# A change to a kernel

A Trainium2 kernel in raw Bass. Each change is traced through the code before it is run; then its result is given, and at the end why.

## The inputs

From the reference program:

~~~python
D_MODEL = 1024
BATCH = 1
SEQ = 512
DEPTH = 1
D_MIX = D_MODEL
GLA_HEADS = 4
GLA_DV = D_MIX // 2 // GLA_HEADS
GLA_DK = GLA_DV // 2
GLA_LOWRANK = 16
GLA_TAU = 16.0
GLA_CHUNK = 64
SWA_HEADS = 8
SWA_KV_HEADS = 2
SWA_HD = (D_MIX - GLA_HEADS * GLA_DV) // SWA_HEADS
SWA_WINDOW = 128
D_FF = 2816
CONV_K = 3
EPS = 1e-6
GLA_Q = GLA_HEADS * GLA_DK
GLA_K = GLA_HEADS * GLA_DK
GLA_V = GLA_HEADS * GLA_DV
GLA_R = GLA_HEADS * GLA_DV
SWA_Q = SWA_HEADS * SWA_HD
SWA_K = SWA_KV_HEADS * SWA_HD
SWA_V = SWA_KV_HEADS * SWA_HD
SPLITS = (GLA_Q, GLA_K, GLA_V, GLA_R, GLA_LOWRANK, SWA_Q, SWA_K, SWA_V)
P_IN = sum(SPLITS)
DEPTH_2 = 2
HEAD_DIM = 64
FOX_HEADS = 8
NSA_HEADS = 8
NSA_KV_GROUPS = 2
NSA_GROUP_SIZE = NSA_HEADS // NSA_KV_GROUPS
CMP_BLOCK = 32
CMP_STRIDE = 16
SLC_BLOCK = 64
N_SELECT = 16
WINDOW = 512
Q_BLOCK = 128
POOL_WINDOWS = (2, 4, 8, 16)
POOL_GROUP = D_MODEL // len(POOL_WINDOWS)
FFN_HIDDEN = -(-8 * D_MODEL // (3 * 256)) * 256
RMS_EPS = 1e-6
BIG = 1e30
def setup_inputs(seed=0):
    out = dict(first_inputs(seed))
    for name, value in second_inputs(seed + 1).items():
        if name != "x":
            out[name + "_2"] = value
    return out
def setup_inputs(seed=0):
    import zlib
    import numpy as np
    out = dict(_drawn_inputs(seed))
    spreads = {}
    factors = {'b_alpha': 2.935,
     'gla_norm': 5.276,
     'q_norm': 8.0,
     'k_norm': 8.0,
     'sinks': 33.816,
     'ffn_norm': 3.578,
     'conv_b': 3.412,
     'nsa_cmp_pe_2': 6.157,
     'pool_scale_2': 3.695}
    for name, (base, spread) in spreads.items():
        noise = np.random.default_rng([zlib.crc32(name.encode()), seed]).standard_normal(out[name].shape)
        drawn = base * np.exp(spread * noise) if base else spread * noise
        out[name] = __import__('jax').numpy.asarray(drawn.astype(out[name].dtype))
    for name, factor in factors.items():
        out[name] = (out[name] * factor).astype(out[name].dtype)
    return out
~~~

## The kernel

This version passes the check below. Parts that the changes do not touch are left out, as marked.

~~~python
import numpy as np
import concourse.bass as bass
from concourse import mybir
from contextlib import ExitStack
P = 128
S = 512
D = 1024
KD = D // P
FF = 2816
KF = FF // P
WU = 8
EPS = 1e-6
# ... lines 13 to 22 left out
RAW, SPL = 4, 2
PHASES = [("in_a", 19), ("out_a", 8), ("up_a", 44), ("down_a", 22), ("in_b", 23), ("out_b", 8),
          ("up_b0", 44), ("down_b0", 22), ("pool", 2), ("up_b1", 44), ("down_b1", 22)]
FIRST, COUNT, ORDER = {}, {}, [p[0] for p in PHASES]
_n = 0
for _name, _c in PHASES:
    FIRST[_name], COUNT[_name] = _n, _c
# ... lines 30 to 37 left out
def raw_loaded(n):
    return 16 * sum(LOADS[n % RAW:n + 1:RAW])
# ... lines 40 to 79 left out
def build(nc, xT, vecs, conv, sinks, w_alpha2, pe, cmp_w1, cmp_w2, weights, yT, flow=FLOW):
# ... lines 81 to 86 left out
    with ctx:
# ... lines 88 to 91 left out
        raw = [sb(f"raw{i}", [P, WU * P]) for i in range(RAW)]
# ... lines 93 to 201 left out
        raw_ready = [sem(f"raw_ready{i}") for i in range(RAW)]
        hi_done, lo_done, unit_done = sem("hi_done"), sem("lo_done"), sem("unit_done")
# ... lines 204 to 289 left out
        def raw_of(n):
            return raw[n % RAW][:, :].rearrange("p (k c) -> p k c", c=S // 2) if n == POOL_1 else raw[n % RAW][:, :]
        def whigh(n):
            if n == 2:
                return oh[:, 0:WU * P]
            if n == POOL_1:
                return map_pieces(alo, 8)
            if n in KEPT:
                return hhi[:, KEPT[n] * WU * P:KEPT[n] * WU * P + WU * P]
            return ahi[:, (16 + 2 * EXTRA[n]) * S:(18 + 2 * EXTRA[n]) * S] if n in EXTRA else whi[n % SPL][:, :]
        def wlow(n):
            if n == 2:
                return ol[:, 0:WU * P]
            if n == POOL_1:
                return map_pieces(alo, 12)
            if n in KEPT:
                return hlo[:, KEPT[n] * WU * P:KEPT[n] * WU * P + WU * P]
            return alo[:, (16 + 2 * EXTRA[n]) * S:(18 + 2 * EXTRA[n]) * S] if n in EXTRA else wlo[n % SPL][:, :]
# ... lines 308 to 446 left out
        def _(sp):
# ... lines 448 to 453 left out
            def head_pair(t, n):
                first, c = SOURCE["q"] + 2 * (t % 2), HD * (t // 2)
                sp.dma_start(raw[n % RAW][:, :].rearrange("p (j a c) -> p j a c", a=2, c=HD),
                             weights["in_b"][first:first + 2, :, :].rearrange("a p (j c) -> p j a c", c=P)
                             [:, :, :, c:c + HD]).then_inc(raw_ready[n % RAW], 16)
            def source(p, u):
                return SOURCE[UNITS_B[u]] if p == "in_b" else SOURCE_A[UNITS_A[u]] if p == "in_a" else u
            for p in names:
                n0 = FIRST[p]
                def load(u, i, p=p, n0=n0):
                    n = n0 + u
                    if n >= RAW:
                        sp.wait_ge(lo_done, n - RAW + 1 + 4 * i)
                    if p == "in_b" and UNITS_B[u][0] == "q":
                        head_pair(int(UNITS_B[u][1]), n)
                    else:
                        for first, end, t, c in pieces(p, source(p, u)):
                            sp.dma_start(raw[n % RAW][:, first * P:end * P],
                                         weights[p][bass.ds(t + 4 * i, 1), :, c * P:(c + end - first) * P]
                                         .rearrange("a p c -> (a p) c")).then_inc(raw_ready[n % RAW], 16)
# ... lines 474 to 492 left out
        def _(pool):
# ... lines 494 to 520 left out
            fill(select(distA[:, :], [[-1, 2 * P]], P, 1, ALU.is_ge, BIG))
            select(distA[:, :], [[1, 2 * P]], -1, -1, ALU.is_ge, BIG).then_inc(const_a, 1)
            if "in_a" in names:
                for k in range(1, len(PAIRS_A) + 1):
                    w = P * min(PAIRS_A[k - 1][1] + 1, 2)
                    pool.wait_ge(A["rec"], k)
                    for s in (2 * k - 2, 2 * k - 1):
                        part = pA[:, s % 6, 2 * P - w:2 * P]
                        pool.tensor_scalar(part, part, fcA[:, s:s + 1], invc[:, 0:1], ALU.mult, ALU.mult
                                           ).then_inc(A["scaled"], 1)
            if has_b:
                pool.wait_ge(unit_done, mix_unit + 1)
                for half in range(2):
                    rows = slice(HD * half, HD * half + HD)
                    for kv in range(2):
                        pool.dma_start(cw1[rows, kv, :].rearrange("p (l h) -> p l h", h=HD),
                                       cmp_w1[kv].rearrange("d (l a h) -> d a l h", a=2, h=HD)[:, half]).then_inc(ld_cmp, 16)
                        pool.dma_start(cw2[rows, kv * HD:kv * HD + HD], cmp_w2[kv]).then_inc(ld_cmp, 16)
                        pool.dma_start(cpe[rows, kv * 32:kv * 32 + 32], pe[kv]).then_inc(ld_cmp, 16)
                for buf in (kca[:, :, :], kcb[:, :, :], vcs[:, :, :, :], csr[:, :]):
                    fill(pool.memset(buf.bitcast(f32), 0.0))
                fill(pool.memset(gluv[:, :, :, :], 0.0))
                fill(pool.memset(triang[:, :], 0.0))
                fill(select(triang[:, :], [[-1, P]], 0, 1, ALU.is_ge, -1e32))
                fill(pool.iota(distB[:, :], [[8, S]], -8 * (S - P), -8, allow_small_or_imprecise_dtypes=True))
                fill(select(distB[:, :], [[-1, S]], S - P, 1, ALU.is_ge, -8 * BIG))
                dc = distC[:, :].rearrange("p (b n) -> p b n", n=32)
                pat = [[P, NB], [-16, 32]]
                fill(pool.iota(dc, pat, -31, 1, allow_small_or_imprecise_dtypes=True))
                fill(select(dc, pat, -31, 1, ALU.is_ge, BIG))
                fill(pool.memset(dc[:, :, NCMP:32], BIG))
                fill(pool.memset(seen[:, :], 1.0))
                select(seen[:, :], [[0, 32]], -31, 1, ALU.is_ge, 0.0).then_inc(const_b, 1)
                def over_keys(v):
                    return v.rearrange("p (g n) -> p g n", n=1).broadcast_to([P, 8, 32])
                pg = pc[:, :, :].rearrange("p h (b n) -> p (h b) n", n=32)
                pool.wait_ge(B["gate"], 3)
                for k in range(STEPS_B):
                    for s in (2 * k - 2, 2 * k - 1) if 0 <= k - 1 < NPAIR else []:
                        kind, t, hh, b = item(s)
                        w = P * (b + 1)
                        pool.wait_ge(B["fac"], k)
                        if kind == "fox":
                            pool.tensor_scalar(ptile(s)[:, 0:w], ptile(s)[:, 0:w], fcB[:, s:s + 1], invc[:, 0:1],
                                               ALU.mult, ALU.mult).then_inc(B["scaled"], 1)
                        else:
                            c = HD * b + 32 + 3 * (2 * t + hh) + (1 if kind == "slc" else 2)
                            pool.tensor_scalar(ptile(s)[:, 0:w], ptile(s)[:, 0:w], fcB[:, s:s + 1], gates[:, c:c + 1],
                                               ALU.mult, ALU.mult).then_inc(B["scaled"], 1)
                    for t in range(4):
                        if k == nsa_at(t) + 1:
                            pool.wait_ge(B["cmp"], 5 * t + 1)
                            pool.tensor_tensor(pg, pg, over_keys(cst[:, 0:8]), ALU.subtract).then_inc(B["cmp_pool"], 1)
                        if k == nsa_at(t) + 3:
                            pool.wait_ge(B["cmp"], 5 * t + 5)
                            pool.tensor_tensor(pg, pg, over_keys(cst[:, 8:16]), ALU.mult).then_inc(B["cmp_pool"], 1)
                    for u in finished_at("in_b", k - 1) if k else []:
                        n = mix_unit + u + 2
                        pool.wait_ge(hi_done, n + 1)
                        pool.wait_ge(lo_done, n)
                        pool.tensor_tensor(wlo[n % SPL][:, :], raw[n % RAW][:, :], whi[n % SPL][:, :].bitcast(f32),
                                           ALU.subtract).then_inc(lo_done, 1)
            def lower(e):
                base = H_BASE[e]
                for m in range(KD):
                    pool.wait_ge(h_hi, base + m + 1)
                    pool.wait_ge(hx_ready, 8 * RAMP.index(e) + m + 1)
                    pool.tensor_tensor(tile(hlo, m), hx[:, m % 2, :], tile(hhi, m).bitcast(f32), ALU.subtract
                                       ).then_inc(h_lo, 1)
            if "up_b0" in names:
                lower(4)
            if "pool" in names:
                pool.wait_ge(unit_done, FIRST["down_b0"] + 1)
                for g in range(NPOOL):
                    w = 2 << g
                    pair = band[:, 2 * g:2 * g + 2, :]
                    fill(pool.memset(pair, 1.0 / w))
                    fill(pool.tensor_copy(band[:, 2 * g + 1, 0:w - 1], invc[:, 0:w - 1]))
                    fill(select(pair, [[0, 2], [-1, P + MAXW]], w - 1, 1, ALU.is_ge, 0.0))
                fill(select(band[:, :, :], [[0, 2 * NPOOL], [1, P + MAXW]], 0, -1, ALU.is_ge, 0.0))
# ... lines 601 to 606 stand in the diff
                for half in range(2):
                    for m in ON_POOL:
                        pool.wait_ge(last_scaled, KD * half + m + 1)
                        pool.tensor_tensor(half_tile(x, m, half), half_tile(x, m, half), half_tile(mt, m, half), ALU.add
                                           ).then_inc(last_added, 1)
        @block.scalar
        def _(act):
            def split_hi(n, i):
                act.wait_ge(raw_ready[n % RAW], raw_loaded(n) + 16 * i)
                if n in EXTRA:
                    act.wait_ge(unit_done, n - EXTRA[n] - 7 if n < FIRST["pool"] else FIRST["pool"])
                elif n in KEPT:
                    act.wait_ge(unit_done, KEPT_AFTER[n])
                elif n in END_LAST:
                    act.wait_ge(unit_done, END_LAST[n])
                elif n == POOL_0:
                    act.wait_ge(unit_done, FIRST["down_b0"] + END_UNIT + 1)
                elif n == POOL_1:
                    act.wait_ge(half_done, HALF_BASE["down_b0"] + 2)
                elif EXTRA.get(n - AHEAD, SPL) < SPL:
                    act.wait_ge(unit_done, n - AHEAD - EXTRA[n - AHEAD])
                elif n > SPL:
                    act.wait_ge(unit_done, n - SPL + 1 + 4 * i)
                act.activation(whigh(n), raw_of(n), ACT.Copy).then_inc(hi_done, 1)
            def evacuate(p, u, i):
                n = FIRST[p] + u
                if p[:2] == "in":
                    return
                if p[:2] == "up":
                    if u % 2:
                        hidden(p, u, i)
                elif p[:4] == "down":
                    if u in DOWN_END:
                        m = DOWN_END[u]
                        if m in DOWN_INNER:
                            act.wait_ge(down_done, DOWN_BASE[p] + DOWN_INNER.index(m) + 1)
                        else:
                            act.wait_ge(unit_done, n + 1)
                        normalized(p, m, m % 4, None)
                elif p[:3] == "out":
                    act.wait_ge(unit_done, n + 1)
                    normalized(p, u, out_bank(p, u), None)
            def normalized(p, m, bank, scale):
                if p in XMODE:
                    act.wait_ge(evac[p], m + 1)
                if m >= 2:
                    act.wait_ge(sq_used, sq_base[p] + m - 1)
                src = tile(x, m) if p in XMODE else ps[:, bank, :]
                scale = 1.0 if scale is None else scale
                if p in XMODE:
                    act.activation(tile(hhi, m), tile(x, m), ACT.Copy, scale=col(GAIN[NEXT[p]], m)).then_inc(h_hi, 1)
                if m == KD - 1 and p in LAST_IN_HALVES:
                    for half in HALVES:
                        act.activation(sq[:, m % 2, half], ps[:, bank, half], ACT.Square, scale=scale).then_inc(sq_ready, 1)
                else:
                    act.activation(sq[:, m % 2, :], src, ACT.Square, scale=scale).then_inc(sq_ready, 1)
                if p not in XMODE and not (p == "pool" and m < DVE_COPIES):
                    act.activation(tile(mt, m), ps[:, bank, :], ACT.Copy).then_inc(evac[p], 1)
            def hidden(p, u, i):
                k, f, fi = hid, u // 2, 2 * i
                done = pair_base[p] + f + fi
                if f >= 1 or p != "up_a":
                    act.wait_ge(k["prod"], done)
                if p == "up_a":
                    for s in range(2):
                        c = f + s * KF
                        act.wait_ge(evac[p], u + s + 4 * i)
                        act.activation(cvt[:, s, :], pre[:, s, :], ACT.Identity,
                                       bias=convw[:, bass.ds(3 * 2 * KF + c + fi, 1)],
                                       scale=convw[:, bass.ds(2 * 2 * KF + c + fi, 1)]).then_inc(k["tap2"], 1)
                    act.wait_ge(k["tap0"], 2 * f + 1 + 2 * fi)
                    act.activation(sil[:, :], cvt[:, 0, :], ACT.Silu).then_inc(k["silu"], 1)
                else:
                    act.wait_ge(evac[p], u + 4 * i)
                    act.activation(sil[:, :], pre[:, 0, :], ACT.Silu).then_inc(k["silu"], 1)
                act.wait_ge(k["prod"], done + 1)
                act.activation(tile(ahi, f + fi), gated[:, :], ACT.Copy).then_inc(k["ahi"], 1)
            def gemm(p):
                n0, count = FIRST[p], ALONE.get(p, COUNT[p])
                if p[:2] == "up":
# ... lines 687 to 1089 left out
        def _(dve):
            def split_lo(n, i):
                dve.wait_ge(hi_done, n + 1 + 4 * i)
                dve.tensor_tensor(wlow(n), raw_of(n), whigh(n).bitcast(f32),
                                  ALU.subtract).then_inc(lo_done, 1)
# ... lines 1095 to 1164 left out
            def hidden(p, u, i):
# ... lines 1166 to 1177 left out
                if p == "up_a" and u == COUNT[p] - 1:
                    split_lo(FIRST[p] + u + 2, 0)
# ... lines 1180 to 1202 left out
                dve.tensor_tensor(tile(alo, f + fi), gated[:, :], tile(ahi, f + fi).bitcast(f32),
                                  ALU.subtract).then_inc(k["alo"], 1)
            def gemm(p):
# ... lines 1206 to 1208 left out
                def step(u, i):
                    split_lo(n0 + u, i)
# ... lines 1211 to 1214 left out
                if n0 in EXTRA:
                    split_lo(n0 + AHEAD + 1, 0)
# ... lines 1217 to 1222 left out
                if p in IN_HALVES:
                    units(dve, first, END_UNIT + 3, count, step)
                    for u in range(END_UNIT + 3, COUNT[p]):
                        split_lo(n0 + u, 0)
# ... lines 1227 to 1230 left out
                for k in range(2):
                    if k == 0 and n0 + count in EXTRA:
                        split_lo(n0 + count, 0)
# ... lines 1234 to 1236 left out
                    if n0 + count in EXTRA:
                        for n in range(n0 + count + 1, n0 + count + AHEAD) if k == 0 else [n0 + count + AHEAD]:
                            split_lo(n, 0)
                    elif n0 + count + k < n_units:
                        split_lo(n0 + count + k, 0)
            def clear_sum(p):
                e = next(e for e, q in STREAMED.items() if q == p)
                dve.memset(sumsq[:, :], 0.0).then_inc(zeroed, 1)
                dve.wait_ge(zeroed, sorted(STREAMED).index(e) + 1)
            def beside(p, u):
                evacuate(p, u, 0)
                n = FIRST[p] + u + 2
                if n < n_units:
                    split_lo(n, 0)
            def norm(e):
                if e == 0:
                    dve.wait_ge(ld_gain, 16)
                    for m in range(KD):
                        lower(e, H_BASE[e], m)
                    split_lo(1, 0)
                    split_lo(2, 0)
                    for m in range(1, KD):
                        squares_added(e, m)
            def squares_added(e, m):
                k = SUMMED.index(e)
                dve.wait_ge(ramp_sq, 8 * k + m + 1)
                if m >= 2:
                    dve.wait_ge(ramp_sum, 7 * k + m - 1)
                dve.tensor_tensor(sumsq[:, :] if m == KD - 1 else ps[:, BANK_MS, :], sq[:, m % 2, :],
                                  ps[:, BANK_MS, :], ALU.add).then_inc(ramp_sum, 1)
            def lower(e, base, m):
                dve.wait_ge(h_hi, base + m + 1)
                dve.scalar_tensor_tensor(out=tile(hlo, m), in0=tile(x, m), scalar=col(GAIN[e], m),
                                         in1=tile(hhi, m).bitcast(f32), op0=ALU.mult, op1=ALU.subtract
                                         ).then_inc(h_lo, 1)
            def post(e):
                if e == LAST:
                    return
                ramp(e)
            def half_summed(p, m, half):
                q, cols = m + 2 * half, HALVES[half]
                dve.wait_ge(sq_ready, sq_base[p] + q + 1)
                dve.wait_ge(sq_used, sq_base[p] + q)
                dve.tensor_tensor(sumsq[:, cols], sumsq[:, cols], sq[:, q % 2, cols], ALU.add).then_inc(sq_used, 1)
            def handover():
                p = "down_b0"
                def half_lower(m, half):
                    dve.wait_ge(h_hi, H_BASE[6] + KD * half + m + 1)
                    dve.scalar_tensor_tensor(out=half_tile(alo, m, half), in0=half_tile(x, m, half), scalar=col(GAIN[6], m),
                                             in1=half_tile(ahi, m, half).bitcast(f32), op0=ALU.mult, op1=ALU.subtract
                                             ).then_inc(h_lo, 1)
                def half_post(m, half):
                    y = half_tile(mt, m, half)
                    dve.scalar_tensor_tensor(out=y, in0=y, scalar=col(GAIN[5], m), in1=rstd[:, HALVES[half]],
                                             op0=ALU.mult, op1=ALU.mult).then_inc(post_done, 1)
                    if m >= 1:
                        half_lower(m - 1, half)
                    dve.wait_ge(post_done, X_BASE[5] + KD * half + m + 1)
                    dve.tensor_tensor(half_tile(x, m, half), half_tile(x, m, half), y, ALU.add).then_inc(x_done, 1)
                half_summed(p, 6, 0)
                def squares_added_up(i):
                    dve.wait_ge(bsq_ready, 2 * i + 2)
                    if i >= 2:
                        dve.wait_ge(squares_sum, i - 1)
                    dve.tensor_tensor(square_pair(0), square_pair(0), square_pair(i), ALU.add).then_inc(squares_sum, 1)
                half_summed(p, 7, 0)
                dve.wait_ge(rstd_ready, STAT_BASE[5] + 1)
                dve.wait_ge(evac[p], KD)
                for m in range(KD):
                    half_post(m, 0)
                    if m == 1:
                        split_lo(POOL_0, 0)
                    if m == 4:
                        squares_added_up(1)
                        half_summed(p, 6, 1)
                    if m == 6:
                        squares_added_up(2)
                half_summed(p, 7, 1)
                half_lower(KD - 1, 0)
                squares_added_up(3)
                split_lo(POOL_1, 0)
                dve.wait_ge(rstd_ready, STAT_BASE[5] + 2)
                dve.wait_ge(evac[p], KD + 2)
# ... lines 1320 to 1325 stand in the diff
                clear_sum("pool")
            def z_out(half, g):
                dve.wait_ge(*map_done(half, g))
                for b in range(2 * half + ACT_Z[half, g], 2 * half + 2):
                    dve.tensor_scalar(zt[:, b, g * GW:g * GW + GW],
                                      ps[:, Z_BANK[g][half], (b % 2) * GW:(b % 2) * GW + GW],
                                      rcol[:, b:b + 1], None, ALU.mult).then_inc(B["zc_dve"], 1)
            def ramp(e):
                base = X_BASE[e]
                gain = gscale[:, 0:1] if e == 7 else col(GAIN[e])
                for half in range(2):
                    cols = HALVES[half]
                    out = ps[:, BANKS_T[0], cols]
                    dve.wait_ge(rstd_ready, STAT_BASE[e] + half + 1)
                    dve.scalar_tensor_tensor(out=out, in0=half_tile(mt, 0, half), scalar=gain, in1=ps[:, BANK_RSTD, cols],
                                             op0=ALU.mult, op1=ALU.mult).then_inc(post_done, 1)
                    dve.wait_ge(post_done, base + half + 1)
                    dve.tensor_tensor(half_tile(x, 0, half), half_tile(x, 0, half), out, ALU.add).then_inc(x_done, 1)
                for m in range(1, KD):
                    out = ps[:, BANKS_T[m % 2], :]
                    if m >= 2:
                        dve.wait_ge(x_done, base + m)
                    dve.scalar_tensor_tensor(out=out, in0=tile(mt, m),
                                             scalar=gscale[:, m:m + 1] if e == 7 else col(GAIN[e], m),
                                             in1=ps[:, BANK_RSTD, :], op0=ALU.mult, op1=ALU.mult).then_inc(post_done, 1)
                    dve.wait_ge(post_done, base + m + 2)
                    dve.tensor_tensor(tile(x, m), tile(x, m), out, ALU.add).then_inc(x_done, 1)
                    if m >= 3:
                        squares_added(e + 1, m - 2)
                squares_added(e + 1, KD - 2)
                squares_added(e + 1, KD - 1)
            def ending(p):
                for half in range(2):
                    for m in END_ROWS:
                        half_summed(p, m, half)
                    last_post(half)
            def last_post(half):
                dve.wait_ge(rstd_ready, STAT_BASE[LAST] + half + 1)
                dve.wait_ge(evac[ENDING], END_ROWS[0] + 2 * half + 2)
                for m in range(KD):
                    k = ON_DVE.index(m) if m in ON_DVE else None
                    done = len(ON_DVE) * half + (k or 0)
                    if k is not None and done >= 2:
                        dve.wait_ge(last_sum, done - 1)
                    out = half_tile(mt, m, half) if k is None else ps[:, BANKS_T[done % 2], HALVES[half]]
                    dve.scalar_tensor_tensor(out=out, in0=half_tile(mt, m, half), scalar=col(GAIN[LAST], m),
                                             in1=ps[:, BANK_RSTD, HALVES[half]], op0=ALU.mult, op1=ALU.mult
                                             ).then_inc(last_scaled, 1)
                    if k is not None:
                        dve.wait_ge(last_scaled, KD * half + m + 1)
                        dve.tensor_tensor(half_tile(x, m, half), half_tile(x, m, half), out, ALU.add).then_inc(last_sum, 1)
            def mix_a():
                p = "in_a"
                def normed(i):
                    name = NORMS[i]
                    out = tile(za, ZGV + name) if i >= 5 else arow(name)
                    gain = "gla_norm" if i >= 5 else "k_norm" if i == 0 else "q_norm"
                    dve.wait_ge(A["nrstd"], i + 1)
                    if i >= 5:
                        dve.wait_ge(A["oc"], name + 1)
                    else:
                        dve.wait_ge(evac[p], UNIT_A[name] + 1)
                    dve.scalar_tensor_tensor(out=out, in0=out, scalar=col(gain), in1=rst2[:, i % 2, :],
                                             op0=ALU.mult, op1=ALU.mult).then_inc(A["nq"], 1)
                gk, gq = za[:, ZGK * S:ZGK * S + 2 * S], za[:, ZGQ * S:ZGQ * S + 2 * S]
                dve.wait_ge(ld_vec, 48)
                for t in range(2):
                    dve.wait_ge(A["logit"], t + 1)
                    dve.tensor_scalar(tile(la, t), ps[:, 6 + t, :], col("b_alpha", t), None, ALU.add
                                      ).then_inc(A["logit_b"], 1)
                beside(p, 6)
                normed(0)
                normed(1)
                dve.wait_ge(A["lsig"], 3)
                dve.scalar_tensor_tensor(out=la[:, :], in0=la[:, :], scalar=0.0, in1=eb[:, :], op0=ALU.min,
                                         op1=ALU.subtract).then_inc(A["decay"], 1)
                dve.wait_ge(A["decay"], 1)
                for t in range(2):
                    dve.tensor_tensor_scan(tile(cum, t), segm[:, :], tile(la, t), 0.0, ALU.mult, ALU.add
                                           ).then_inc(A["decay"], 1)
                    beside(p, 7 + t)
                dve.wait_ge(A["decay"], 3)
                for t in range(2):
                    cv = tile(cum, t).rearrange("p (n c) -> p n c", c=CHUNK)
                    ev = tile(kd, t).rearrange("p (n c) -> p n c", c=CHUNK)
                    dve.tensor_tensor(ev, cv[:, :, CHUNK - 1:CHUNK].broadcast_to([P, NCH, CHUNK]), cv,
                                      ALU.subtract).then_inc(A["rest"], 1)
# ... lines 1413 to 1431 left out
                for k in range(STEPS_A):
# ... lines 1433 to 1468 left out
                    if k >= 6 and k % 4 == 2:
                        t = k // 4 - 1
                        dve.wait_ge(A["ohi"], t + 1)
                        dve.tensor_tensor(tile(ol, 4 + t), ps[:, 4, :], tile(oh, 4 + t).bitcast(f32), ALU.subtract
                                          ).then_inc(A["olo"], 1)
                    for u in ended(p, k):
                        n = FIRST[p] + u + 2
                        split_lo(n, 0)
                for u in finished_at(p, STEPS_A - 1):
                    beside(p, u)
                for h in range(5):
# ... lines 1480 to 1484 left out
                    if h:
                        dve.wait_ge(A["ohi"], 4 + h)
                        dve.tensor_tensor(tile(ol, h - 1), tile(za, ZGV + h - 1), tile(oh, h - 1).bitcast(f32), ALU.subtract
                                          ).then_inc(A["olo"], 1)
            def mix_b():
                p = "in_b"
                def convert(i):
# ... lines 1492 to 1494 left out
                    dve.scalar_tensor_tensor(out=dst[other, :], in0=zrow(name)[own, :], scalar=conv_scale(name, h),
                                             in1=dst[own, :].bitcast(f32), op0=ALU.mult, op1=ALU.subtract
                                             ).then_inc(B["conv_lo"], 1)
                def values(j, bank, out):
                    v = out.rearrange("p b h c -> p (b h) c")
                    dve.wait_ge(B["v_hi"], j + 1)
                    return dve.tensor_tensor(v[:, :, HD:P], ps[:, bank, :].rearrange("p (a d) -> p a d", d=HD),
                                             v[:, :, 0:HD].bitcast(f32), ALU.subtract)
# ... lines 1503 to 1511 left out
                dve.scalar_tensor_tensor(out=pB[0:8, 0, :], in0=pB[0:8, 0, :], scalar=0.0, in1=pB[0:8, 1, :],
                                         op0=ALU.min, op1=ALU.subtract).then_inc(B["forget"], 1)
# ... lines 1514 to 1528 left out
                dve.tensor_tensor(csr[32:40, :], pB[0:8, 2, :], csr[0:8, :].bitcast(f32), ALU.subtract
                                  ).then_inc(B["forget"], 1)
                evacuate(p, 9, 0)
                for g in range(2):
                    own, other = halves(g)
                    dve.wait_ge(B["cm_hi"], 2 * g + 2)
                    for dst, rows in ((kca, other), (kcb, own)):
                        dve.tensor_tensor(dst[rows, g, 0:NCMP], ps[own, 4, 0:NCMP], kca[own, g, 0:NCMP].bitcast(f32),
                                          ALU.subtract).then_inc(B["cm_lo"], 1)
# ... lines 1538 to 1540 left out
                for k in range(STEPS_B):
# ... lines 1542 to 1548 left out
                            w = P * (b + 1)
                            if kind == "fox":
                                dve.wait_ge(B["misc_free"], MISC_NO["nc", t, hh] + 1)
                                bias, scale = ncb[:, hh, 0:w], -0.125
                            else:
                                bias, scale = distB[:, S - w:S], -0.125 * SLOPE[2 * t + hh]
                            dve.wait_ge(B["s"], s + 1)
                            if s >= 6:
                                dve.wait_ge(B["t"], s - 5)
                            dve.tensor_tensor_reduce(out=ptile(s)[:, 0:w], in0=ps[:, s % 2, 0:w], in1=bias,
                                                     scale=scale, scalar=3e38, op0=ALU.add, op1=ALU.min,
                                                     accum_out=nmB[:, s:s + 1]).then_inc(B["m"], 1)
                    if k == 0:
                        for b in range(NB):
                            r = slice(32 * b, 32 * b + 32)
                            dve.wait_ge(B["cm_hi"], 4 + b + 1)
                            dve.tensor_tensor(vcs[r, b, :, HD:P], ps[r, 2:4, 0:HD],
                                              vcs[r, b, :, 0:HD].bitcast(f32), ALU.subtract).then_inc(B["cm_lo"], 1)
                        split_lo(FIRST[p] + 11, 0)
                    if 0 <= k - 2 < NPAIR:
                        j = k - 2
                        for s in (2 * j, 2 * j + 1):
                            n = item(s)[3] + 1
                            dve.wait_ge(B["hi"], s + 1)
                            dve.tensor_tensor(ptl[:, j % 2, 0:n, s % 2, :],
                                              ps[:, 2 + s % 2, 0:n * P].rearrange("p (j q) -> p j q", q=P),
                                              pth[:, j % 2, 0:n, s % 2, :].bitcast(f32), ALU.subtract
                                              ).then_inc(B["lo"], 1)
                    for o, (last, kind, t, c) in enumerate(FILLS):
                        if last + 4 == k:
                            dve.wait_ge(B["half"], o + 1)
                            part, rest = ps[0:HD, 4 + o % 2, :], sq[0:HD, o % 2, :]
                            if kind == "fox":
                                dve.tensor_tensor(outf[HD * c:HD * c + HD, t * S:t * S + S], part, rest, ALU.add
                                                  ).then_inc(B["on"], 1)
                            for hh in range(2) if kind == "nsa" else []:
                                q, r = (4 + (2 * t + hh) % 4) * S + 2 * P * c, HD * (t // 2)
                                part4, rest4 = [v.rearrange("p (b h q) -> p b h q", h=2, q=P)[:, :, hh, :]
                                                for v in (part, rest)]
                                dve.tensor_tensor(outf[r:r + HD, q:q + 2 * P]
                                                  .rearrange("p (b q) -> p b q", q=P), part4, rest4, ALU.add
                                                  ).then_inc(B["on"], 1)
                    for i in range(len(CONV)):
                        if CONV_AT[i] == k:
                            convert(i)
                    for t in range(4):
                        cmp = B["cmp"]
                        if k == nsa_at(t):
                            dve.wait_ge(B["misc"], MISC_NO["cs", t, 0] + 1)
                            dve.scalar_tensor_tensor(out=pc[:, :, :],
                                                     in0=distC[:, :].rearrange("p (h c) -> p h c", h=1)
                                                     .broadcast_to([P, 2, P]), scalar=-8.0,
                                                     in1=ps[:, 7, 0:2 * P].rearrange("p (h c) -> p h c", c=P),
                                                     op0=ALU.mult, op1=ALU.add).then_inc(B["misc_free"], 1)
                        if k == nsa_at(t) + 1:
                            dve.wait_ge(B["misc_free"], MISC_NO["cs", t, 0] + 1)
                            dve.tensor_reduce(cmax, pg, AX.X, ALU.max).then_inc(cmp, 1)
                        if k == nsa_at(t) + 3:
                            dve.wait_ge(B["cexp"], 2 * t + 2)
                            dve.tensor_reduce(csum, pg, AX.X, ALU.add).then_inc(cmp, 1)
                            dve.wait_ge(cmp, 5 * t + 2)
                            dve.reciprocal(csum, csum).then_inc(cmp, 1)
                            dve.wait_ge(cmp, 5 * t + 3)
                            cg = gv[:, :, 32 + 6 * t:38 + 6 * t].rearrange("p b (h r) -> p h b r", r=3)[:, :, :, 0]
                            cv = csum.rearrange("p (h b) -> p h b", b=NB)
                            dve.tensor_tensor(cv, cv, cg, ALU.mult).then_inc(cmp, 2)
                    for kind, t, h in misc_at(k):
                        if kind == "ct":
                            dve.wait_ge(B["ct_hi"], t + 1)
                            dve.tensor_tensor(pcl[:, :], ps[:, 7, 0:2 * P], pch[:, :].bitcast(f32), ALU.subtract
                                              ).then_inc(B["misc_free"], 1)
                        if kind == "fv":
                            values(2 + t, 7, fvs).then_inc(B["misc_free"], 1)
                    for j, m in enumerate(OUT_ORDER):
                        if SPLIT_AT[j] == k:
                            dve.wait_ge(B["ohi"], j + 1)
                            dve.tensor_tensor(tile(hlo, m), tile(outf, m), tile(hhi, m).bitcast(f32), ALU.subtract
                                              ).then_inc(B["olo"], 1)
                    for u in finished_at(p, k):
                        evacuate(p, u, 0)
# ... lines 1629 to 1647 stand in the diff
            for kind, what in flow:
                if kind == "norm":
                    if what == 0:
                        split_lo(0, 0)
                    norm(what)
                elif what == "pool":
                    pool_layer()
                elif kind == "gemm":
                    gemm(what)
                elif kind == "post":
                    post(what)
                elif kind == "mix_a":
                    mix_a()
                elif kind == "mix_b":
                    mix_b()
        @block.tensor
        def _(pe_):
            def three(out, n, j, hi, lo, start, stop):
                wh, wl = whigh(n)[:, j * P:j * P + P], wlow(n)[:, j * P:j * P + P]
                pe_.matmul(out, wh, hi, start=start, stop=False)
                pe_.matmul(out, wh, lo, start=False, stop=False)
                return pe_.matmul(out, wl, hi, start=False, stop=stop)
            def operand_ready(p, k):
                if p in RSTD_OF:
                    pe_.wait_ge(h_lo, H_BASE[RSTD_OF[p]] + k + 1)
                else:
                    pe_.wait_ge(A["olo"] if p == "out_a" else B["olo"], k + 1)
            def block_mm(p, u, j, bank, first, last):
                hi, lo = tile(hhi, j), tile(hlo, j)
                if p == "out_a":
                    hi, lo = tile(oh, j), tile(ol, j)
                return three(ps[:, bank, :], FIRST[p] + u, j, hi, lo, first, last)
            def beside(p, start, end):
                for g in range(start, end):
                    u, j = ALONE[p] + g // 8, g % 8
                    if j == 0:
                        pe_.wait_ge(lo_done, FIRST[p] + u + 1)
                        if unit_bank(p, u) < 4:
                            pe_.wait_ge(evac[p], u - 3)
                        elif unit_bank(p, u - 1) == 6:
                            pe_.wait_ge(evac[p], u)
                    last = block_mm(p, u, j, unit_bank(p, u), j == 0, j == 7)
                    if j == 7:
                        last.then_inc(unit_done, 1)
            def gemm(p):
                n0 = FIRST[p]
                up = {"down_a": "up_a", "down_b0": "up_b0", "down_b1": "up_b1"}.get(p)
                def step(u, i):
                    n = n0 + u
                    if n in EXTRA:
                        if u == 0:
                            ramp(p)
                        return
                    if n < 2:
                        if n == 0:
                            opening()
                        return
                    pe_.wait_ge(lo_done, n + 1 + 4 * i)
                    if up:
                        if u == 0:
                            pe_.wait_ge(hid["alo"], pair_base[up] + KF - 1)
                        for j in range(WU):
                            m, r = (WU * u + j) // KF, (WU * u + j) % KF
                            if r == 0 and m >= 4:
                                pe_.wait_ge(evac[p], m - 3)
                            if m == 0 and r == KF - 1:
                                pe_.wait_ge(hid["alo"], pair_base[up] + KF)
                            last = three(ps[:, m % 4, :], n, j, tile(ahi, r), tile(alo, r), r == 0, r == KF - 1)
                            if r == KF - 1 and j < WU - 1:
                                last.then_inc(down_done, 1)
                        last.then_inc(unit_done, 1)
                        return
                    if u >= 4:
                        pe_.wait_ge(evac[p], u - 3 + 4 * i)
                    e = RSTD_OF.get(p)
                    order = {"out_a": [4, 5, 6, 7, 0, 1, 2, 3], "out_b": OUT_ORDER}.get(p, range(KD))
                    for k, j in enumerate(order):
                        if u < 2 and k < EARLY.get(p, 0):
                            continue
                        if u == 0:
# ... lines 1728 to 1740 left out
            def ending(p):
                n0 = FIRST[p]
                def block(g, out, cols, first, last):
                    n, j, r = n0 + g // WU, g % WU, g % KF
                    wh, wl = whigh(n)[:, j * P:j * P + P], wlow(n)[:, j * P:j * P + P]
# ... lines 1746 to 1749 left out
                pe_.wait_ge(lo_done, n0 + END_UNIT + 1)
# ... lines 1751 to 1753 left out
                for half in range(2):
                    for m in END_ROWS:
                        pe_.wait_ge(evac[p], m - 3 if half == 0 else m - 1)
                        for g in range(KF * m, KF * m + KF):
                            if g % WU == 0:
                                pe_.wait_ge(lo_done, n0 + g // WU + 1)
# ... lines 1760 to 1773 left out
            def opening():
# ... lines 1775 to 1777 left out
                for u, j in [(u, j) for u in range(2) for j in range(KD)]:
                    if j == 0:
                        pe_.wait_ge(lo_done, u + 1)
# ... lines 1781 to 1784 left out
            def keep_clock(e, count):
                n = FIRST[FED[e + 1]]
                pe_.wait_ge(lo_done, n + 1)
                for k in range(count):
                    pe_.matmul(ps[:, 0, :], whigh(n)[:, 0:P], whigh(n)[:, 0:S], start=True, stop=True)
            def ramp(p):
                n0, base = FIRST[p], H_BASE[RSTD_OF[p]]
                def low(k):
                    pe_.wait_ge(h_lo, base + k + 1)
                    for u in range(AHEAD):
                        last = pe_.matmul(ps[:, u, :], whigh(n0 + u)[:, k * P:k * P + P], tile(hlo, k), start=False,
# ... lines 1796 to 1798 left out
                pe_.wait_ge(lo_done, n0 + AHEAD)
                for k in range(KD):
                    pe_.wait_ge(h_hi, base + k + 1)
                    for u in range(AHEAD):
                        for part, w in enumerate((whigh(n0 + u), wlow(n0 + u))):
# ... lines 1804 to 1822 left out
            def mix_a():
# ... lines 1824 to 1945 left out
                for u in range(2):
                    pe_.wait_ge(lo_done, FIRST["out_a"] + u + 1)
# ... lines 1948 to 1950 left out
            def mix_b():
# ... lines 1952 to 1984 left out
                def early(j):
# ... lines 1986 to 1989 left out
                    for u in range(2):
                        if j == 0:
                            pe_.wait_ge(lo_done, FIRST["out_b"] + u + 1)
# ... lines 1993 to 2100 left out
            def pool_layer():
# ... lines 2102 to 2109 left out
                def linear(half, g):
                    n = FIRST[p] + g // 2
                    pe_.wait_ge(lo_done, n + 1)
                    for b in (2 * half, 2 * half + 1):
                        out = ps[:, Z_BANK[g][half], (b % 2) * GW:(b % 2) * GW + GW]
                        for k in range(2):
# ... lines 2116 to 2119 left out
                            if g < 2:
                                c = (g % 2) * 2 * GW + k * GW
                                wh, wl = whigh(n)[:, c:c + GW], wlow(n)[:, c:c + GW]
# ... lines 2123 to 2250 left out
~~~

## The check

Each version is built for the chip and then run in the instruction-level simulator with its race detector on. The run must end, and the outputs must be finite and agree with the reference within bounds. A version can fail by a data race, a semaphore race, a deadlock, NaN or inf, wrong values, a read of memory that it has not written, or a refusal by the build. The simulator fills memory that was never written with NaN and refuses most reads of bytes that still belong to an earlier tile.

## Change 1, to the kernel above

~~~diff
--- before.py
+++ after.py
@@ -601,6 +601,10 @@
                 pool.tensor_tensor(band[:, :, 0:P], band[:, :, 0:P],
                                    ident[:, :].rearrange("p (a t) -> p a t", a=1).broadcast_to([P, 2 * NPOOL, P]),
                                    ALU.subtract).then_inc(B["band"], 1)
+                n = FIRST["pool"] + 3
+                pool.wait_ge(hi_done, n + 1)
+                pool.wait_ge(lo_done, n)
+                pool.tensor_tensor(wlow(n), raw[n % RAW][:, :], whigh(n).bitcast(f32), ALU.subtract).then_inc(lo_done, 1)
             if "up_b1" in names:
                 lower(8)
             if flow[-1] == ("post", LAST):
@@ -1320,6 +1324,7 @@
                 for m in range(KD):
                     half_post(m, 1)
                 half_lower(KD - 1, 1)
+                split_lo(FIRST["pool"] + 2, 0)
                 dve.wait_ge(rcol_ready, 1)
                 z_out(0, 2)
                 z_out(0, 3)
@@ -1629,19 +1634,16 @@
             def pool_layer():
                 p = "pool"
                 handover()
-                split_lo(FIRST[p] + 2, 0)
                 dve.tensor_tensor(gscale[:, :], vec[:, VEC["pool_scale"]:VEC["pool_scale"] + KD],
                                   vec[:, VEC[GAIN[7]]:VEC[GAIN[7]] + KD], ALU.mult).then_inc(B["gscale"], 1)
                 dve.wait_ge(rcol_ready, 2)
                 for g in range(NPOOL):
                     z_out(1, g)
-                split_lo(FIRST[p] + 3, 0)
                 for m in range(KD):
                     residual(p, m, MEAN_BANK[m])
                     if m < DVE_COPIES:
                         dve.tensor_copy(tile(mt, m), ps[:, MEAN_BANK[m], :]).then_inc(B["mcopy"], 1)
-                    if m == 2:
-                        split_lo(FIRST[p] + 4, 0)
+                split_lo(FIRST[p] + 4, 0)
                 split_lo(FIRST[p] + 5, 0)
                 dve.wait_ge(B["gscale"], 1)
                 dve.wait_ge(B["mcopy"], DVE_COPIES)
~~~

### Trace

1. The hunks in order.
 - Pool block, after `B["band"]`: new split of unit `FIRST["pool"] + 3`, waiting on `hi_done` and `lo_done`. It reads `raw[n % RAW]` and `whigh(n)`, writes `wlow(n)`, and increments `lo_done`.
 - `handover` on DVE: `split_lo(FIRST["pool"] + 2, 0)` added after `half_lower(KD - 1, 1)`, before `rcol_ready`.
 - `pool_layer` on DVE: the +2 and +3 splits removed; the +4 split moved from `m == 2` to after the residual loop, next to +5.

2. Numbers. PHASES gives in_a 0, out_a 19, up_a 27, down_a 71, in_b 93, out_b 116, up_b0 124, down_b0 168, pool 190, up_b1 192. The four units are 192, 193, 194 and 195. Their raw slots are 0, 1, 2 and 3. `gemm` for up_b1 starts with `split_lo(n0 + AHEAD + 1, 0)`. With 195 the last unit split before it, the next is 196, so AHEAD = 3 and 192 to 194 sit in EXTRA with indices 0 to 2.

3. Operands of the new Pool instruction. `wlow(193)` is `alo[:, 18*S:20*S]`, 1024 columns; `whigh(193)` is the same range of `ahi`; `raw[1]` is [P, 1024]. All are SBUF and end within 22 tiles. The Trainium skill bars GpSimd from PSUM, and Pool already runs the same subtract of `raw` and `whi` in this kernel, so the operation is legal.

4. Is the destination free? Act's `split_hi(193)` waits `unit_done >= 190`, so every down_b0 matmul reading `alo` is finished before `hi_done` reaches 194. Pool waits `hi_done >= 194`, inheriting that. `handover` writes `alo` tiles 0 to 7, and POOL_0 and POOL_1 start their pieces at 8 and 12. The inner layout of `map_pieces` is left out, but the printed starts do not point at tile 18. Closed by the wait on `hi_done`.

5. Could the early 192 split hang DVE? It needs `hi_done >= 193`, and `split_hi(192)` waits `unit_done >= 190`, which down_b0 alone supplies. Act's issue position for that split is left out. If it followed a wait on `zc_dve`, DVE would be stuck; no printed line shows this.

6. Count of `lo_done` up to the Pool split. DVE does 190, 191 and 192, reaching 193. Pool waits `lo_done >= 193`, then raises it to 194. Pool is thus ordered after 192. Nothing here fails.

7. Is DVE's 194 split ordered after Pool's 193? `split_lo(194)` waits only `hi_done >= 195`. On Act, `split_hi(194)` is in EXTRA and waits its raw load and `unit_done >= 190`. The raw load waits `lo_done >= 194 - 4 + 1 = 191`. None needs the 193 split. The residual loop stands before it on DVE, but Pool increments `B["band"]` before the new split, so means that depend on the band do not cover it. `lower(8)` follows on Pool but belongs to the later up_b1 feed. The body of `residual` is left out. From the printed edges, DVE may increment to 194 while Pool is still working.

8. Who waits for that value? SP's load of 197 goes into `raw[1]`, whose previous holder is 193, with `wait_ge(lo_done, 197 - 4 + 1)` = 194. Two increments can meet it: Pool's for 193 or DVE's for 194. In the second case the DMA overwrites `raw[1]` while Pool reads it. Before the change all these increments were made by DVE in unit order, so value 194 meant 193 was done.

9. Next value. `split_lo(195)` waits `hi_done >= 196`; Act's part waits `unit_done >= 192 - 0 = 192`, and its load waits `lo_done >= 192`. Neither names 193. Three increments then compete. PE's `ramp` has `pe_.wait_ge(lo_done, n0 + AHEAD)`, that is 195, reachable as 193 plus DVE's two. PE would then read `wlow(193)` unfinished. The ramp also waits `h_hi`, produced after `post(7)`, but no printed edge there leads back to Pool's split.

10. Does moving +4 behind the residual loop close it? It gives Pool more time on the timeline. It adds no semaphore wait, since DVE never waits `lo_done` there. A delay on one queue does not order another engine's completion: the Trainium skill describes the engines as independent processors synchronized through semaphores.

11. Weighing. Operands and slot reuse hold. The early 192 split carries a small hang risk through unseen Act order. The main finding is `lo_done`, incremented by Pool for 193 and by DVE for 194 and 195 with no printed order, while waits at 194 and 195 take the count as unit order. Its data consequences, on `raw[1]` and `alo`, follow from the ambiguous wait. The forecast is a semaphore race, with some doubt for an ordering edge in unprinted lines.

Verdict before the run: it fails with a semaphore race (chance of passing: 32 in 100).

### Result

The version failed with a semaphore race.

~~~text
SemaphoreRace: DVE (I-5383) increments semaphore 105:lo_done from 194 to 195 and is not ordered after SP (I-12177)'s wait for it >= 194, which can be met by Pool (I-1055) (incremented it to 194) and also by this update: on hardware the wait may pass after either.
~~~

## Trying a fix

Steps 7 and 8 found it: SP's wait for `lo_done` >= 194 can be met by Pool's increment (unit 193) or DVE's (unit 194). A repair can order DVE's after Pool's; one DVE wait before the 194 split also settles step 9's 195.

~~~diff
--- before.py
+++ after.py
@@ -1644,4 +1644,5 @@
                     if m < DVE_COPIES:
                         dve.tensor_copy(tile(mt, m), ps[:, MEAN_BANK[m], :]).then_inc(B["mcopy"], 1)
+                dve.wait_ge(lo_done, FIRST[p] + 4)
                 split_lo(FIRST[p] + 4, 0)
                 split_lo(FIRST[p] + 5, 0)
~~~

`FIRST[p] + 4` is 194, the count after Pool's split of 193, so DVE's increments to 195 and 196 now follow Pool's and the count is in unit order again. Pool's split needs `hi_done` 194 and DVE's own 193, both issued before the new wait, so no cycle shows in printed lines. The remaining risk is Act's unprinted issue order and a second race hidden behind the first; both look small. Chance of passing: 88 in 100.

The patched version passed the check.

The patched version passed, so the added wait cures the race in the simulator; it was not run on a chip. It gives up the overlap of Pool's split of 193 with DVE's split of 194 and the DVE work behind it. The split of 193 on Pool, the early split of 192 and the late split of 194 all stay. The forecast's "both issued before the new wait" holds for DVE's count of 193; `hi_done` is raised by Act, whose issue order there is left out.

## Why change 1 failed

The rule behind the message: an increment that a `>=` wait did not count, but that could meet it in place of one that it counted, must be ordered after that wait or after the increments that the wait counted. DVE's increment for 194 was ordered after neither SP's wait for 194 nor Pool's increment. Before the change DVE made these increments in unit order, so the count alone said which unit was split. The Trainium skill's overview says engines run in parallel and synchronize only through semaphores, so on a chip the DMA could overwrite `raw[1]` while Pool reads it, if the late order occurs; that was not run.

The trace in hindsight. The forecast was right. Steps 7 and 8 decided it and hold. Step 4 has one false detail: the pieces that start at 8 and 12 are the high and low parts of POOL_1 in `whigh` and `wlow`, not POOL_0 and POOL_1; its conclusion, that the destination is free, rests on the `hi_done` wait and stands. The doubts in step 5 (Act's issue position) and step 7 (the body of `residual`) rested on left-out lines. The message confirms that no edge orders DVE's increment there, and the patched version keeps the early split of 192 and passes, so the hang of step 5 does not occur in the simulator. The same wait also covers the ambiguity at 195 that step 9 named, since both DVE increments now follow Pool's.

To carry over. When one increment of a semaphore counted in unit order moves to another engine, check both handovers: that the new engine's increment is ordered after the old one's last increment, and that the old engine's next increment is ordered after the new one's increment, or in each case after every wait that counts the earlier one.
